# A change to a kernel

A Trainium2 kernel in raw Bass. Each change is traced through the code before it is run; then its result is given, and at the end why.

## The inputs

From the reference program:

~~~python
D_MODEL = 1024
BATCH = 1
SEQ = 256
DEPTH = 2
GRID_W = 64
CTX_LEN = 256
FNET_GROUPS = 4
FNET_GROUP_DIM = 128
FNET_WIDTH = FNET_GROUPS * FNET_GROUP_DIM
NA_HEADS = 8
NA_HEAD_DIM = 64
NA_WIDTH = NA_HEADS * NA_HEAD_DIM
NA_KH = 8
NA_KW = 16
NA_SCALE = NA_HEAD_DIM ** -0.5
MLA_HEADS = 8
MLA_Q_LORA = 256
MLA_KV_LORA = 128
MLA_NOPE_DIM = 64
MLA_ROPE_DIM = 32
MLA_V_DIM = 64
MLA_WIDTH = MLA_HEADS * MLA_V_DIM
MLA_SCALE = (MLA_NOPE_DIM + MLA_ROPE_DIM) ** -0.5
ATTN_BLOCK = 128
ROPE_BASE = 10000.0
N_BRANCH = 3
BRANCH_DIM = 512
FFN_HIDDEN = -(-8 * D_MODEL // (3 * 256)) * 256
NORM_EPS = 1e-5
DEEPNORM_ALPHA = (2 * DEPTH) ** 0.25
DEEPNORM_BETA = (8 * DEPTH) ** -0.25
IN_SIZES = (FNET_WIDTH, NA_WIDTH, NA_WIDTH, NA_WIDTH, MLA_Q_LORA, MLA_KV_LORA, MLA_ROPE_DIM, N_BRANCH * D_MODEL)
IN_DIM = int(sum(IN_SIZES))
IN_OFFSETS = [int(v) for v in np.cumsum(IN_SIZES)[:-1]]
N_MIXERS = 2
N_LAYERS_A = (DEPTH + N_MIXERS - 1) // N_MIXERS
LRU_WIDTH = D_MODEL
def setup_inputs(seed=0):
    out = dict(first_inputs(seed))
    for name, value in second_inputs(seed + 1).items():
        if name != "x":
            out[name + "_2"] = value
    return out
def setup_inputs(seed=0):
    import zlib
    import numpy as np
    out = dict(_drawn_inputs(seed))
    spreads = {}
    factors = {'c_ctx': 3.597,
     'b_mod': 3.173,
     'mla_q_norm_g': 8.0,
     'mla_kv_norm_g': 8.0,
     'w_qr': 4.685,
     'na_rpb': 8.0,
     'norm_mix_g_2': 3.459,
     'lru_b_y_2': 8.0,
     'lru_b_in_2': 6.433,
     'lru_conv_b_2': 5.9,
     'lru_b_a_2': 8.0,
     'lru_b_x_2': 8.0,
     'lru_b_out_2': 22.759,
     'norm_ffn_g_2': 3.703,
     'pool_scale_2': 4.201}
    for name, (base, spread) in spreads.items():
        noise = np.random.default_rng([zlib.crc32(name.encode()), seed]).standard_normal(out[name].shape)
        drawn = base * np.exp(spread * noise) if base else spread * noise
        out[name] = jnp.asarray(drawn.astype(out[name].dtype))
    for name, factor in factors.items():
        out[name] = (out[name] * factor).astype(out[name].dtype)
    return out
~~~

## The kernel

This version passes the check below. Parts that the changes do not touch are left out, as marked.

~~~python
from contextlib import ExitStack
import numpy as np
import concourse.bass as bass
from concourse import mybir
F32 = mybir.dt.float32
F32R = mybir.dt.float32r
ALU = mybir.AluOpType
ACT = mybir.ActivationFunctionType
AX = mybir.AxisListType
P = 128
D = 1024
KT = D // P
SEQ = 256
CTX = 256
TOK = SEQ + CTX
# ... lines 16 to 18 left out
NA_SCALE = 64 ** -0.5
MLA_SCALE = 96 ** -0.5
LN_EPS = 1e-5
RMS_EPS = 1e-6
ALPHA = 4 ** 0.25
# ... lines 24 to 26 left out
C_ID, C_COS, C_SIN, C_WIN, C_ROT, C_SEL = 0, 128, 384, 640, 704, 736
# ... lines 28 to 32 left out
VECTORS = [
    ("ln_in_g", 8), ("ln_in_b", 8), ("c", 8), ("c_ctx", 8), ("b_mod", 96), ("c_2", 8), ("b_mod_2", 96),
    ("ln1_g", 16), ("ln1_b", 16), ("ln2_g", 16), ("ln2_b", 16), ("mla_q_norm_g", 4),
    ("mla_kv_norm_g", 2), ("norm_mix_g_2", 16), ("norm_ffn_g_2", 16), ("lru_b_y_2", 8), ("lru_b_in_2", 8),
    ("lru_conv_w_2", 32), ("lru_conv_b_2", 8), ("lru_b_a_2", 8), ("lru_b_x_2", 8), ("lru_lambda_2", 8),
    ("lru_b_out_2", 8), ("pool_scale_2", 8), ("final_norm_g_2", 8),
# ... lines 39 to 69 left out
    norm = (SEQ * P) ** -0.5
    for half in range(2):
        rows = slice(half * P, half * P + P)
        at = C_DFT + 256 + half * SEQ
# ... lines 74 to 86 left out
    reciprocal = memset = matmul = transpose = dma_start = wait_ge = then_inc = mul = copy = done
    tensor_tensor_scan = done
class Counts:
    def __init__(self, eng, sems, own, dry=False):
        self.eng, self.sems, self.names, self.dry = eng, sems, own, dry
        self.start = {n: 0 for n in sems}
        self.count = {n: 0 for n in own}
        self.turn, self.stride = None, {}
        self.bank = {}
    def s(self, name):
        return self.start[name]
    def value(self, name, value):
        if self.turn is not None and self.stride.get(name):
            assert value > 0, (name, value)
            return self.turn * self.stride[name] + value
        assert value > 0 or self.dry, (name, value)
        return value
    def at(self, name, further=0):
        return self.value(name, self.start[name] + further)
    def own(self, name):
        return self.value(name, self.count[name])
    def up(self, name, by=1):
        assert name in self.names, name
        self.count[name] += by
        return self.sems[name]
# ... lines 112 to 126 left out
def build(nc, A, out, const):
# ... lines 128 to 138 left out
    X = sb("X", [P, KT, TOK])
    def pair(name, rows):
        n = rows * TOK
        both = sb(name, [P, 2 * n + 64], F32R)
        def at(shift):
            return [both[:, j * n + shift:(j + 1) * n + shift].rearrange("p (k t) -> p k t", k=rows) for j in range(2)]
# ... lines 145 to 150 left out
    SIDE = sb("SIDE", [P, KT, 512])
# ... lines 152 to 154 left out
    VEC = sb("VEC", [P, 4, P])
    MODT = sb("MODT", [P, 4, 48, 3])
    CC = sb("CC", [P, KT, 32])
    CON = sb("CON", [P, C_KEEP])
    ONES = sb("ONES", [P, P])
    MODROW = sb("MODROW", [P, 512])
    DER = sb("DER", [P, 12, KT])
# ... lines 162 to 164 left out
    def reg(name, at, shape, dt=F32):
        return sb(name, shape, dt, at=REG + 4 * at)
# ... lines 167 to 191 left out
    S1 = reg("S1", 10240, [P, TOK])
    S2 = reg("S2", 10752, [P, TOK])
    SQR = reg("SQR", 11264, [P, 2, TOK])
    MU = reg("MU", 11776, [P, TOK])
    RSTD = reg("RSTD", 12288, [P, TOK])
    VAR = reg("VAR", 12800, [P, TOK])
    NT = reg("NT", 0, [P, 2, TOK])
    A32 = reg("A32", 1024, [P, 2, TOK])
    XIN = nc.alloc_sbuf_tensor_at("XIN", [P, 4, D], F32, offset=MACC_AT)
    EARLY1, EARLY2, EARLY3 = (sb(f"EARLY{j + 1}", [P, KT, 512], at=at)
                              for j, at in enumerate((AH_AT, AL_AT, YH_AT)))
    VROWS = reg("VROWS", 8192, [P, 4, P])
# ... lines 204 to 213 left out
    PS = [stack.enter_context(nc.psum_tensor(f"ps{b}", [P, 512], F32)) for b in range(8)]
    sem = {n: stack.enter_context(nc.semaphore(n)) for names in OWN.values() for n in names}
    Y8H, Y8L = (YB[:, j * 4 * TOK + SHIFT:(j + 1) * 4 * TOK + SHIFT].rearrange("p (k n) -> p k n", k=KT) for j in range(2))
    H_IN = [(HH, HL), [h[:, :, SHIFT:SHIFT + SEQ] for h in (HH, HL)]]
    IDENT = CON[:, C_ID:C_ID + P]
# ... lines 219 to 223 left out
    place, tile_, row_ = {}, 0, 0
# ... lines 225 to 227 left out
        place[name] = (tile_, row_)
# ... lines 229 to 232 left out
    def mod(mat, chunk, v, k=None):
        if k is None:
            return MODT[:, mat, 8 * chunk:8 * chunk + 8, v]
        return MODT[:, mat, 8 * chunk + k, v:v + 1]
    wmod = [A["w_mod"][0], A["w_mod"][1], A["w_mod_2"][0], A["w_mod_2"][1]]
    bmod = [("b_mod", 0), ("b_mod", 48), ("b_mod_2", 0), ("b_mod_2", 48)]
    def rows(w):
        return w.rearrange("(k p) n -> p k n", p=P)
# ... lines 241 to 248 left out
        def __init__(self, mat, chunk, per_turn=0):
            self.mat, self.chunk, self.per_turn = mat, chunk, per_turn
        def at(self, K):
            return self.chunk if not self.per_turn or K.turn is None else K.turn * self.per_turn + self.chunk
        def sp(self, e, K, j):
            if K.s("side_rows") + j:
                e.wait_ge(sem["side_rows"], K.at("side_rows", j))
# ... lines 256 to 270 left out
                e.wait_ge(sem["side_added"], K.at("side_added", j))
# ... lines 272 to 278 left out
        def flip(self, e, K, j):
            e.wait_ge(sem["side_rows"], K.at("side_rows", j + 1))
            e.transpose(MODROW[:, :], PS[4][:, :]).then_inc(K.up("side_flipped"), 1)
        def pe_turn(self, e, K, j):
            e.wait_ge(sem["side_flipped"], K.at("side_flipped", j + 1))
# ... lines 284 to 287 left out
            e.wait_ge(sem["side_turned"], K.at("side_turned", j + 1))
# ... lines 289 to 297 left out
    class SideOnDve(Side):
        flip_at = 2
        def __init__(self, mat, chunk, per_turn=0, parts=((0, range(0, 3)), (1, range(3, KT)))):
            super().__init__(mat, chunk, per_turn)
            self.v = 0 if mat < 2 else 2
            self.parts = dict(parts)
        def pe_rows(self, e, K, j):
            pass
# ... lines 306 to 310 left out
                    e.tensor_scalar(MODROW[:, :], SIDE[:, k, :], v, None, ALU.mult).then_inc(K.up("dve_done"), 1)
                    continue
                e.wait_ge(sem["dve_done"], K.own("dve_done"))
# ... lines 314 to 316 left out
        def flip(self, e, K, j):
            e.wait_ge(sem["side_summed"], K.own("side_summed"))
            e.transpose(VAR[:, :], MODROW[:, :]).then_inc(K.up("dve_done"), 1)
            e.wait_ge(sem["dve_done"], K.own("dve_done"))
            e.tensor_reduce(SIDESUM[:, :], VAR[:, :].rearrange("p (b i) -> p b i", i=32), AX.X, ALU.add) \
                .then_inc(K.up("side_flipped"), 1)
# ... lines 323 to 325 left out
            e.wait_ge(sem["side_flipped"], K.at("side_flipped", j + 1))
# ... lines 327 to 332 left out
        def dve(self, e, K, j):
            e.wait_ge(sem["side_turned"], K.at("side_turned", j + 1))
            c = self.at(K)
            name, first = bmod[self.mat]
# ... lines 337 to 339 left out
            bias = VEC[:, t, bass.ds(4 * c + (r + first), 4)] if dyn else VEC[:, t, r + first + 4 * c:r + first + 4 * c + 4]
            e.tensor_tensor(dst, PS[5][:, 0:4], bias, ALU.add).then_inc(K.up("side_added"), 1)
    class Unit:
# ... lines 343 to 349 left out
        tokens = (0, TOK)
        nxt = None
        loaded = False
        ready = None
        hold = False
# ... lines 355 to 361 stand in the diff
            self.tokens = tokens or self.tokens
            self.offs = offs or self.offs
            self.rhs = rhs or self.rhs
# ... lines 365 to 371 stand in the diff
            return self.tokens
        def sp(self, e, K):
            if not self.loaded:
                self.load(e, K)
            if self.side:
                self.side.sp(e, K, 0)
        def load(self, e, K):
            for p in range(2):
                if K.s("products"):
                    e.wait_ge(sem["weight_low"], K.at("weight_low", 2 * p - 6))
                e.dma_start(RAW[p][:, 0:self.kt, :], self.src(K, p)).then_inc(K.up(f"pair{p}_loaded", 16), 16)
        def split_act(self, e, K, m, loads):
            p = m // 2
            e.wait_ge(sem[f"pair{p}_loaded"], K.at(f"pair{p}_loaded", 16 * loads))
            kt, o = self.kt, self.offs[m]
            e.activation(SH[:, m, 0:kt, :], RAW[p][:, 0:kt, o:o + P], ACT.Copy).then_inc(K.up("weight_high"), 1)
        def split_dve(self, e, K, m):
            p = m // 2
            e.wait_ge(sem["weight_high"], K.at("weight_high", m + 1))
            kt, o = self.kt, self.offs[m]
            e.tensor_tensor(SL[:, m, 0:kt, :], RAW[p][:, 0:kt, o:o + P], SH[:, m, 0:kt, :].bitcast(F32),
                            ALU.subtract).then_inc(K.up("weight_low"), 1)
        def order(self):
            first = 4 if self.by_k else 2 if self.late else 0
            early = 0 if self.by_k else self.kt - self.late
            steps = [(m, k) for m in range(first) for k in range(early)]
            if self.by_k:
                steps += [(m, k) for k in range(early, self.kt) for m in range(first)]
            else:
                steps += [(m, k) for m in range(first) for k in range(early, self.kt)]
# ... lines 402 to 410 stand in the diff
                    self.mid.pe(e, K)
                c0, c1 = self.wide(m)
                ps = PS[self.bank0 + m][:, 0:c1 - c0]
                xh, xl = self.moving(m, k, c0, c1)
                if k == 0:
                    e.wait_ge(sem["weight_low"], K.at("weight_low", m - 3))
                    reader, count = K.bank[self.bank0 + m]
                    e.wait_ge(sem[reader], K.value(reader, count))
                part = self.part(m, k)
                if part > waited and self.ready:
                    producer, per_k = self.ready
                    e.wait_ge(sem[producer], K.at(producer, part + 1 - self.rhs_count if per_k else 0))
# ... lines 423 to 438 left out
        def part(self, m, k):
            return k
# ... lines 441 to 470 left out
        def pool(self, e, K):
            pass
        def read_act(self, e, K, m):
# ... lines 474 to 494 stand in the diff
            if self.per_turn and K.turn is not None:
                return rows(self.w)[:, self.krow:self.krow + self.kt, bass.ds(K.turn * self.per_turn + c, 256)]
            return rows(self.w)[:, self.krow:self.krow + self.kt, c:c + 256]
    class Copied(Columns):
        read = "aaaa"
        def read_act(self, e, K, m):
            c0, c1 = self.wide(m)
            e.activation(self.dst(m), PS[m][:, 0:c1 - c0], self.func, scale=self.scale).then_inc(K.up("act_read"), 1)
# ... lines 503 to 530 left out
        def pool(self, e, K):
            for k in range(KT):
                e.wait_ge(sem["act_read"], K.at("act_read", k - 7))
                e.tensor_tensor(GI[:, k, :], GI[:, k, :], XC[:, k, :], ALU.mult).then_inc(K.up("gated_done"), 1)
        def scan(self, e, K, half):
            t = slice(4 * half, 4 * half + 4)
            e.wait_ge(sem["root_done"], K.at("root_done", 4 * half + 4))
            e.wait_ge(sem["gated_done"], K.at("gated_done", 4 * half + 4))
            e.tensor_tensor(GI[:, t, :], GI[:, t, :], LT[:, t, :], ALU.mult).then_inc(K.up("dve_done"), 1)
            e.wait_ge(sem["dve_done"], K.own("dve_done"))
# ... lines 541 to 547 left out
                e.tensor_tensor(XR[:, t, 0:SEQ], LA[:, t, :], LA[:, t, :], ALU.mult).then_inc(K.up("dve_done"), 1)
                e.wait_ge(sem["dve_done"], K.own("dve_done"))
# ... lines 550 to 580 left out
        def act(self, e, K):
            for m in range(4):
                e.wait_ge(sem["products"], K.at("products", m + 1))
                self.read_act(e, K, m)
            for m in range(4):
                self.nxt.split_act(e, K, m, 2)
# ... lines 587 to 595 left out
            e.wait_ge(sem["act_read"], K.at("act_read", -4 + m + 1))
            if self.b == 0:
                e.tensor_tensor(acc, ps, gate, ALU.mult).then_inc(K.up("dve_read"), 1)
                return
            tmp = HT[:, m % 2, c0:c1]
            e.tensor_tensor(tmp, ps, gate, ALU.mult).then_inc(K.up("dve_read"), 1)
            e.wait_ge(sem["dve_read"], K.own("dve_read"))
            e.tensor_tensor(acc, acc, tmp, ALU.add).then_inc(K.up("dve_done"), 1)
            e.wait_ge(sem["dve_done"], K.own("dve_done"))
            if self.b == 2:
                high, low = H_IN[self.layer]
                e.tensor_copy(high[:, i, c0:c1], acc).then_inc(K.up("dve_done"), 1)
                e.wait_ge(sem["dve_done"], K.own("dve_done"))
# ... lines 609 to 611 left out
        c0, c1 = tokens
        def total(t):
            e.wait_ge(sem["dve_read"], K.at("dve_read", t % 4 + 1))
# ... lines 615 to 620 left out
            e.wait_ge(sem["tile_squared"], K.at("tile_squared", t + 1 if first else t - 2))
            if t > 1:
                e.wait_ge(sem["square_added"], K.own("square_added"))
            e.tensor_tensor(S2[:, c0:c1], S2[:, c0:c1], SQR[:, t % 2, c0:c1], ALU.add).then_inc(K.up("square_added"), 1)
# ... lines 625 to 645 left out
                e.wait_ge(sem["tile_squared"], K.at("tile_squared"))
# ... lines 647 to 649 left out
        def pool(self, e, K):
            if self.stats:
                stats_pool(e, K, self.first, self.tokens, self.mean)
# ... lines 653 to 657 left out
            e.wait_ge(sem["dve_read"], K.at("dve_read", m))
            if t >= 3:
                e.wait_ge(sem["square_added"], K.at("square_added", t - 4))
            elif t == 0 and K.s("square_added"):
                e.wait_ge(sem["square_added"], K.at("square_added"))
            to = S2[:, c0:c1] if t == 0 else SQR[:, t % 2, c0:c1]
            e.activation(to, X[:, t, c0:c1], ACT.Square).then_inc(K.up("tile_squared"), 1)
# ... lines 665 to 674 left out
                e.wait_ge(sem["dve_read"], K.at("dve_read", m - 1))
# ... lines 676 to 682 left out
            e.wait_ge(sem["act_read"], K.at("act_read", j + 1))
# ... lines 684 to 717 left out
    class Norm:
# ... lines 719 to 726 left out
        def sp(self, e, K):
            pass
# ... lines 729 to 768 left out
        def dve_spread(self, e, K):
# ... lines 770 to 792 left out
            e.wait_ge(sem["root_done"], K.at("root_done", 1))
            e.reciprocal(RSTD[:, c0:c1], var).then_inc(K.up("dve_done"), 1)
        def dve(self, e, K):
            c0, c1 = self.tokens
            if self.prep:
                self.prep(e, K)
            if not self.split:
# ... lines 800 to 821 stand in the diff
                    e.tensor_copy(high[:, k, c0:c1], a).then_inc(K.up("dve_done"), 1)
# ... lines 823 to 828 stand in the diff
                e.wait_ge(sem["dve_read"], K.at("dve_read"))
                e.activation(NT[:, 1, c0:c1], X[:, KT - 1, c0:c1], ACT.Square).then_inc(K.up("last_squared"), 1)
            e.activation(SM[:, 8:9], ONES[:, 0:1], ACT.Sqrt).then_inc(K.up("act_done"), 1)
            e.wait_ge(sem["var_done"], K.at("var_done", 1))
            e.activation(VAR[:, c0:c1], VAR[:, c0:c1], ACT.Sqrt).then_inc(K.up("root_done"), 1)
        def act(self, e, K):
            c0, c1 = self.tokens
# ... lines 836 to 842 stand in the diff
                        .then_inc(K.up("x_normed"), 1)
                if self.stats:
                    if k >= 2:
                        e.wait_ge(sem["squares_added"], K.at("squares_added", k - 1))
                    e.wait_ge(sem["x_normed"], K.own("x_normed"))
                    e.activation(A32[:, k % 2, c0:c1], X[:, k, c0:c1], ACT.Square).then_inc(K.up("normed_squared"), 1)
                if self.to == "a":
                    if k >= 2:
                        e.wait_ge(sem["input_low"], K.at("input_low", k - 1))
                    src = t
# ... lines 853 to 858 stand in the diff
                        e.activation(A32[:, k % 2, c:c + SEQ], src[:, at:at + SEQ], ACT.Identity,
                                     bias=self.sh(s, k), scale=self.sc(s, k)) \
                            .then_inc(K.up("modulated" if last else "act_done"), 1)
                if self.to == "out":
# ... lines 863 to 880 stand in the diff
        pe = dve = pool = sp
    class LoadTransform(Load):
        def act(self, e, K):
            e.wait_ge(sem["x_turned"], K.at("x_turned"))
            if K.s("hidden_low"):
                e.wait_ge(sem["hidden_low"], K.at("hidden_low"))
            e.dma_start(DFT[:, 0:1280], const[:, C_DFT:C_DFT + 1280]).then_inc(K.up("constants_loaded", 16), 16)
    class LoadRpb(Load):
        def __init__(self, layer):
            self.layer = layer
        def act(self, e, K):
            e.wait_ge(sem["input_low"], K.at("input_low"))
            flat = A["na_rpb"].rearrange("l h a b -> (l h a b)")
            for r in range(2):
                first = flat.offset + self.layer * 3720 + 464 - (10 - r) * 31 - 15 - 63
                src = bass.AP(flat.tensor, first, [[1, GRID_W], [465, HEADS], [1, RPB_RUN]])
                e.dma_start(RPB[64 * r:64 * r + 64, :, :], src).then_inc(K.up("rpb_loaded", 16), 16)
    class LoadLatentWeights(Load):
        def __init__(self, layer):
            self.layer = layer
# ... lines 901 to 909 left out
        def act(self, e, K):
            e.wait_ge(sem["hidden_low"], K.at("hidden_low"))
            src = const[:, C_POOL:C_ALL].rearrange("p (g t n) -> p g t n", g=4, t=2)
            e.dma_start(MIX[:, :, :, :], src).then_inc(K.up("constants_loaded", 16), 16)
    class Fourier:
        def __init__(self, streams):
            self.streams = streams
            self.high, self.low = Y_IN[2 - streams]
        def sp(self, e, K):
            pass
# ... lines 920 to 975 left out
        def sp(self, e, K):
            pass
# ... lines 978 to 990 left out
        def __init__(self, kind, streams):
            self.kind = kind
            self.high, self.low = Y_IN[2 - streams]
            self.steps = [(s, 2 * hp + j, qt) for s in range(streams) for hp in range(HEADS // 2) for qt in range(2)
                          for j in range(2)]
            self.pairs = len(self.steps) // 4
        def sp(self, e, K):
            pass
# ... lines 999 to 1143 left out
        def __init__(self, nq):
            self.nq = nq
# ... lines 1146 to 1152 left out
        def __init__(self, layer, nq):
            self.layer, self.nq = layer, nq
# ... lines 1155 to 1198 left out
    class Latent:
        def __init__(self, layer, nq):
            self.layer, self.nq = layer, nq
        def sp(self, e, K):
            pass
# ... lines 1204 to 1251 left out
        def dve(self, e, K):
            e.wait_ge(sem["rotated_done"], K.own("rotated_done"))
            def rope(j):
# ... lines 1255 to 1262 left out
                e.tensor_tensor(q, q, t, ALU.add).then_inc(K.up("rotated_done"), 1)
                e.wait_ge(sem["rotated_done"], K.own("rotated_done"))
            for h in range(HEADS):
                e.tensor_copy(K96[64:96, h, :], KR[64:96, :]).then_inc(K.up("rotary_copied"), 1)
                e.wait_ge(sem["qkv_done"], K.at("qkv_done", 2 * h + 2))
                e.tensor_copy(K96[0:64, h, :], PS[5 + 2 * (h % 2)][0:64, :]).then_inc(K.up("keys_copied"), 1)
                if h % 2 and h > 1:
# ... lines 1270 to 1276 stand in the diff
                src = A[name].rearrange(DIMS[len(A[name].shape)]).rearrange("(n p) -> n p", p=P)
                e.dma_start(VROWS[r:r + n, t, :], src).then_inc(K.up(signal, 16), 16)
        def sp(self, e, K):
            e.dma_start(XIN[:, 0:2, :], A["x"][0].rearrange("(t p) d -> p t d", p=P)) \
                .then_inc(K.up("tokens_loaded", 16), 16)
            e.dma_start(XIN[:, 2:4, :], A["ctx"][0].rearrange("(t p) d -> p t d", p=P)) \
# ... lines 1283 to 1392 stand in the diff
            self.tiles = range(4 * half, 4 * half + 4)
            self.half, self.products = half, products
        def sp(self, e, K):
            pass
        pe = act = sp
        def pool(self, e, K):
            for j, k in enumerate(self.tiles):
                e.wait_ge(sem["scanned"], K.at("scanned", k - 7))
                e.wait_ge(sem["act_read"], K.at("act_read", j - 3))
                e.tensor_tensor(XC[:, k, :], XC[:, k, :], GB[:, k, :], ALU.mult).then_inc(K.up("gated_done"), 1)
# ... lines 1403 to 1410 left out
    class LruBias:
        def sp(self, e, K):
            pass
# ... lines 1414 to 1423 left out
        def dve(self, e, K):
            if self.tile0 == 0:
                e.memset(XR[:, :, 0:3], 0.0).then_inc(K.up("dve_done"), 1)
            super().dve(e, K)
# ... lines 1428 to 1488 left out
        def dve(self, e, K):
            for m in range(4):
                self.nxt.split_dve(e, K, m)
# ... lines 1492 to 1560 left out
        def pool(self, e, K):
            pass
# ... lines 1563 to 1573 left out
        def dve(self, e, K):
            for n in range(0, 4, 2):
                e.wait_ge(sem["x_turned"], K.at("x_turned", n + 1))
                e.tensor_copy(OUTS[:, n // 2, 0:512], PS[n][:, :]).then_inc(K.up("copied_out"), 1)
        def act(self, e, K):
            for n in range(1, 4, 2):
                e.wait_ge(sem["x_turned"], K.at("x_turned", n + 1))
                e.activation(OUTS[:, n // 2, 512:1024], PS[n][:, :], ACT.Copy).then_inc(K.up("act_done"), 1)
# ... lines 1582 to 1588 left out
    class LruConst:
        def sp(self, e, K):
            pass
        pe = pool = sp
        def dve(self, e, K):
# ... lines 1594 to 1612 left out
            st(e.tensor_scalar(DER[:, 6, :], z, 8.0, None, ALU.mult))
            e.tensor_scalar(DER[:, 7, :], z, -8.0, None, ALU.mult).then_inc(K.up("lambda_done"), 1)
            e.wait_ge(sem["lambda_done"], K.own("lambda_done"))
# ... lines 1616 to 1630 stand in the diff
            e.wait_ge(sem["side_added"], K.own("side_added"))
            for s in range(streams):
                e.tensor_scalar(DER[:, 4 + s, :], mod(mat, chunk, s), 1.0, None, ALU.add).then_inc(K.up("dve_done"), 1)
                e.wait_ge(sem["dve_done"], K.own("dve_done"))
        return f
    def prep_rms(gname, row, mat, chunk_sc):
        def f(e, K):
            e.wait_ge(sem["side_added"], K.own("side_added"))
            e.scalar_tensor_tensor(out=DER[:, 2, :], in0=mod(mat, chunk_sc, 2), scalar=1.0,
                                   in1=vec(gname, row, 8), op0=ALU.add, op1=ALU.mult).then_inc(K.up("dve_done"), 1)
            e.wait_ge(sem["dve_done"], K.own("dve_done"))
# ... lines 1642 to 1646 left out
    seq = []
    wi = [A["w_in"][l] for l in range(2)]
# ... lines 1649 to 1655 left out
    def up_gated(l, tokens, col, h0, per, side, by_k=False):
        return UpGated(by_k=by_k, rhs=A_IN[l], layer=l, tokens=tokens, col=col, h0=h0, per_turn=per, side=side, ready=("input_low", True))
# ... lines 1658 to 1664 stand in the diff
        tok = (0, N)
        it = sides(l)
# ... lines 1667 to 1680 stand in the diff
        seq.append(Features(w=wi[l], rhs=A_IN[l], cols=(0, 256), tokens=tok, side=next_side(it), dst=lambda m, N=N: FT[:, m, 0:N]))
        seq.append(Values(w=wi[l], rhs=A_IN[l], cols=(1536, 1792), side=next_side(it)))
        def gate(b, half, side=True):
# ... lines 1684 to 1698 left out
        for half in range(2):
            seq.append(Residual(w=A["w_out"][l], cols=(half * 512, half * 512 + 256), tokens=tok, rhs=H_IN[l],
                                ready=("hidden_low", True), late=4 if half == 0 else 0, side=next_side(it), tile0=4 * half, first=half == 0,
                                scale=lambda s, i: DER[:, 4 + s, i:i + 1], prep=prep_gain(l, 2, streams) if half == 0 else None))
        seq.append(Norm(tokens=tok, home=l, g=lambda k: DER[:, 0, k:k + 1], b=lambda k: DER[:, 1, k:k + 1],
                        sc=lambda s, k: DER[:, 2 + s, k:k + 1], sh=lambda s, k, l=l: mod(l, 3, s, k),
                        prep=prep_ln("ln1_g", "ln1_b", 8 * l, ALPHA, l, 4, streams)))
        assert next(it, None) is None, "a modulation chunk has no place"
        def down(krow, kt, half, per, side, last):
            return Down(rhs=H_IN[l], w=A["w_ffn_down"][l], cols=(half * 512, half * 512 + 256), tokens=tok, krow=krow, kt=kt,
                        rhs_count=kt, per_turn=per, side=side, tile0=4 * half, first=half == 0, stats=last, late=0 if half else 2,
                        scale=lambda s, i: DER[:, 4 + s, i:i + 1],
# ... lines 1711 to 1729 left out
    def mlp(layer):
        w1, w2 = A["ffn_w1_2"][layer], A["ffn_w2_2"][layer]
        def part(base, per, first, last=False):
            units = [UpSquared(rhs=A_IN[1], by_k=first and u == 0, w=w1, cols=(base * P + 512 * u, base * P + 512 * u + 256), per_turn=per * P, h0=4 * u,
                               ready=("input_low", True)) for u in range(2)]
            units += [Down(rhs=H_IN[1], w=w2, cols=(half * 512, half * 512 + 256), tokens=lat, krow=base, kt=8, per_turn=per,
                           tile0=4 * half, first=half == 0, stats=last, mean=False, rhs_count=8,
                           late=0 if half else 4,
                           scale=lambda s, i: mod(2 + layer, 5, 2, i)) for half in range(2)]
# ... lines 1739 to 1750 left out
    seq += [Residual(w=A["lru_w_out_2"][0], cols=(half * 512, half * 512 + 256), tokens=lat, tile0=4 * half,
                     first=half == 0, mean=False, folded=half == 0, rhs=(Y8H, Y8L), ready=("hidden_low", True),
                     late=0 if half else 4, scale=lambda s, i: mod(2, 2, 2, i)) for half in range(2)]
# ... lines 1754 to 1761 left out
    groups = []
    for s in seq:
        if isinstance(s, tuple):
            groups.append((s[1], s[2]) if s[0] == "loop" else (1, s[1]))
        else:
            groups.append((1, [s]))
# ... lines 1768 to 1774 stand in the diff
    return {"sp": section.sp, "act": section.act, "dve": section.dve, "pe": section.pe, "pool": section.pool}[engine]
def after_turns(bank, begin, stride, turns):
    return {b: (reader, v + stride[reader] * (turns - 1) if v > begin[reader] else v)
            for b, (reader, v) in bank.items()}
def count_signals(groups, sems):
# ... lines 1780 to 1859 left out
~~~

## The check

Each version is built for the chip and then run in the instruction-level simulator with its race detector on. The run must end, and the outputs must be finite and agree with the reference within bounds. A version can fail by a data race, a semaphore race, a deadlock, NaN or inf, wrong values, a read of memory that it has not written, or a refusal by the build. The simulator fills memory that was never written with NaN and refuses most reads of bytes that still belong to an earlier tile.

## Change 1, to the kernel above

~~~diff
--- before.py
+++ after.py
@@ -355,7 +355,7 @@
         def __init__(self, w=None, cols=None, tokens=None, offs=None, rhs=None, rhs_count=KT, side=None, ready=None,
                      dst=None, func=None, scale=1.0, layer=0, col=0, h0=0, krow=0, kt=None, per_turn=0, tile0=0, b=0,
                      half=0, u=0, first=True, stats=None, mean=True, folded=False, prep=None,
-                     by_k=False, late=0):
+                     by_k=False, late=0, rows_at=0):
             self.w, self.cols, self.rhs_count, self.side, self.dst, self.scale = w, cols, rhs_count, side, dst, scale
             self.layer, self.col, self.h0, self.krow, self.per_turn, self.tile0 = layer, col, h0, krow, per_turn, tile0
             self.b, self.half, self.u, self.first, self.mean, self.folded, self.prep = b, half, u, first, mean, folded, prep
@@ -365,7 +365,7 @@
             self.ready = ready or self.ready
             self.func = func or self.func
             self.kt = kt or self.kt
-            self.by_k, self.late = by_k, late
+            self.by_k, self.late, self.rows_at = by_k, late, rows_at
             if stats is not None:
                 self.stats = stats
         def wide(self, m):
@@ -402,9 +402,9 @@
             return steps + [(m, k) for m in range(first, 4) for k in range(self.kt)]
         def pe(self, e, K):
             waited = -1
-            if self.side and self.by_k:
-                self.side.pe_rows(e, K, 0)
             for m, k in self.order():
+                if self.side and self.by_k and (m, k) == (0, self.rows_at):
+                    self.side.pe_rows(e, K, 0)
                 if self.side and (m, k) == (3, 0) and not self.by_k:
                     self.side.pe_rows(e, K, 0)
                 if self.mid and (m, k) == (2, 0):
@@ -474,21 +474,6 @@
             pass
         def read_dve(self, e, K, m):
             pass
-    class First:
-        def __init__(self, unit):
-            self.unit = unit
-            unit.loaded = True
-        def sp(self, e, K):
-            self.unit.load(e, K)
-        def pe(self, e, K):
-            pass
-        pool = pe
-        def act(self, e, K):
-            for m in range(4):
-                self.unit.split_act(e, K, m, 1)
-        def dve(self, e, K):
-            for m in range(4):
-                self.unit.split_dve(e, K, m)
     class Columns(Unit):
         def src(self, K, p):
             c = self.cols[p]
@@ -800,22 +785,11 @@
                 self.dve_spread(e, K)
             e.wait_ge(sem["dve_done"], K.own("dve_done"))
             high, low = A_IN[self.home]
-            def centre(k):
-                t = NT[:, k % 2, c0:c1]
-                if k >= 2:
-                    r = "x_normed" if self.write_x or self.to != "a" else "modulated"
-                    e.wait_ge(sem[r], K.at(r, k - 1))
-                if self.mean:
-                    if k >= 2 or self.split:
-                        e.tensor_tensor(t, X[:, k, c0:c1], MU[:, c0:c1], ALU.subtract).then_inc(K.up("dve_done"), 1)
-                        e.wait_ge(sem["dve_done"], K.own("dve_done"))
-                    e.tensor_tensor(t, t, RSTD[:, c0:c1], ALU.mult).then_inc(K.up("centred"), 1)
-                else:
-                    e.tensor_tensor(t, X[:, k, c0:c1], RSTD[:, c0:c1], ALU.mult).then_inc(K.up("centred"), 1)
-            centre(0)
+            if not self.split:
+                self.centre(e, K, 0)
             for k in range(KT):
-                if k + 1 < KT:
-                    centre(k + 1)
+                if k + 1 < KT and (k or not self.split):
+                    self.centre(e, K, k + 1)
                 if self.to == "a":
                     e.wait_ge(sem["modulated"], K.at("modulated", k + 1))
                     a = A32[:, k % 2, c0:c1]
@@ -823,6 +797,19 @@
                     e.wait_ge(sem["dve_done"], K.own("dve_done"))
                     e.tensor_tensor(low[:, k, c0:c1], a, high[:, k, c0:c1].bitcast(F32), ALU.subtract) \
                         .then_inc(K.up("input_low"), 1)
+        def centre(self, e, K, k):
+            c0, c1 = self.tokens
+            t = NT[:, k % 2, c0:c1]
+            if k >= 2:
+                r = "x_normed" if self.write_x or self.to != "a" else "modulated"
+                e.wait_ge(sem[r], K.at(r, k - 1))
+            if self.mean:
+                if k >= 2 or self.split:
+                    e.tensor_tensor(t, X[:, k, c0:c1], MU[:, c0:c1], ALU.subtract).then_inc(K.up("dve_done"), 1)
+                    e.wait_ge(sem["dve_done"], K.own("dve_done"))
+                e.tensor_tensor(t, t, RSTD[:, c0:c1], ALU.mult).then_inc(K.up("centred"), 1)
+            else:
+                e.tensor_tensor(t, X[:, k, c0:c1], RSTD[:, c0:c1], ALU.mult).then_inc(K.up("centred"), 1)
         def act_root(self, e, K):
             c0, c1 = self.tokens
             if not self.split and not self.summed and not self.paired:
@@ -836,7 +823,7 @@
             if not self.split:
                 self.act_root(e, K)
             for k in range(KT):
-                e.wait_ge(sem["centred"], K.at("centred", k + 1))
+                e.wait_ge(sem["centred"], K.at("centred", k - 1 if self.split else k + 1))
                 t = NT[:, k % 2, c0:c1]
                 if self.write_x:
                     e.activation(X[:, k, c0:c1], t, ACT.Identity, bias=self.b(k), scale=self.g(k)) \
@@ -853,6 +840,8 @@
                     if self.write_x:
                         e.wait_ge(sem["x_normed"], K.own("x_normed"))
                         src = X[:, k, c0:c1]
+                    if self.split and k == 0:
+                        e.wait_ge(sem["dve_done"], K.at("dve_done", 2))
                     for s, c in enumerate(range(c0, c1, SEQ)):
                         last = c + SEQ == c1
                         at = c - c0
@@ -863,18 +852,6 @@
                     e.activation(OUTT[:, k, :], t, ACT.Copy, scale=self.g(k)).then_inc(K.up("x_normed"), 1)
         def pool(self, e, K):
             pass
-    class Spread:
-        def __init__(self, norm):
-            self.norm = norm
-        def sp(self, e, K):
-            pass
-        pool = sp
-        def pe(self, e, K):
-            self.norm.pe_sums(e, K)
-        def act(self, e, K):
-            self.norm.act_root(e, K)
-        def dve(self, e, K):
-            self.norm.dve_spread(e, K)
     class Load:
         def sp(self, e, K):
             pass
@@ -1270,7 +1247,12 @@
                     rope(h // 2 - 1)
             rope(3)
     SM_ROPE = reg("ROPE_T", 11264, [P, 2, SEQ])
-    class Start:
+    class Opening:
+        ROWS = (4, 3)
+        places = (SIDE, EARLY1, EARLY2, EARLY3)
+        def __init__(self, unit, norm):
+            self.unit, self.norm = unit, norm
+            unit.loaded = True
         def vectors(self, e, K, names, signal):
             for name, n in names:
                 t, r = place[name]
@@ -1283,110 +1265,131 @@
                 .then_inc(K.up("tokens_loaded", 16), 16)
             e.wait_ge(sem["dve_done"], K.at("dve_done", 1))
             self.vectors(e, K, VECTORS[13:], "vectors_loaded")
+            self.unit.load(e, K)
+            for j in range(4):
+                e.dma_start(self.places[j][:, :, :], rows(wmod[0])[:, :, j * 512:(j + 1) * 512]) \
+                    .then_inc(K.up(f"chunk{j}_loaded", 16), 16)
         def act(self, e, K):
             e.dma_start(CON[:, :], const[:, 0:C_KEEP]).then_inc(K.up("constants_loaded", 16), 16)
             e.wait_ge(sem["dve_done"], K.at("dve_done", 1))
             self.vectors(e, K, VECTORS[:13], "constants_loaded")
             for k in range(KT):
-                e.wait_ge(sem["dve_read"], K.at("dve_read", k + 1))
-                if k >= 2:
-                    e.wait_ge(sem["dve_done"], K.at("dve_done", 4 + 2 * k - 3))
-                e.activation(NT[:, k % 2, :], X[:, k, :], ACT.Square).then_inc(K.up("act_done"), 1)
+                e.wait_ge(sem["x_turned"], K.at("x_turned", k + 1))
+                e.activation(X[:, k, :], PS[k % 4][:, :], ACT.Copy).then_inc(K.up("act_read"), 1)
+                if k >= 3:
+                    e.wait_ge(sem["square_added"], K.at("square_added", k - 2))
+                to = NT[:, k % 2, :] if k else S2[:, :]
+                e.activation(to, PS[k % 4][:, :], ACT.Square).then_inc(K.up("tile_squared"), 1)
             e.wait_ge(sem["copied_out"], K.at("copied_out", 1))
             for v, name in enumerate(("c", "c_ctx", "c_2")):
                 e.activation(CC[:, :, v], vec(name, 0, 8), ACT.Silu).then_inc(K.up("silu_done"), 1)
+            for m in range(4):
+                self.unit.split_act(e, K, m, 1)
+            self.norm.act_root(e, K)
+        def pool(self, e, K):
+            for k in range(1, KT):
+                e.wait_ge(sem["tile_squared"], K.at("tile_squared", k + 1))
+                if k > 1:
+                    e.wait_ge(sem["square_added"], K.own("square_added"))
+                e.tensor_tensor(S2[:, :], S2[:, :], NT[:, k % 2, :], ALU.add).then_inc(K.up("square_added"), 1)
         def dve(self, e, K):
             e.memset(VROWS[:, :, :], 0.0).then_inc(K.up("dve_done"), 1)
             e.memset(ONES[:, :], 1.0).then_inc(K.up("dve_done"), 1)
             e.memset(SM[:, :], 0.0).then_inc(K.up("dve_done"), 1)
             e.memset(CC[:, :, :], 0.0).then_inc(K.up("dve_done"), 1)
-            def add(k):
+            for k in range(KT):
+                e.wait_ge(sem["x_turned"], K.at("x_turned", k + 1))
                 if k:
-                    e.wait_ge(sem["dve_done"], K.own("dve_done"))
-                e.wait_ge(sem["dve_read"], K.at("dve_read", k + 1))
-                if k:
-                    e.tensor_tensor(S1[:, :], S1[:, :], X[:, k, :], ALU.add).then_inc(K.up("dve_done"), 1)
+                    e.wait_ge(sem["dve_read"], K.own("dve_read"))
+                    e.tensor_tensor(S1[:, :], S1[:, :], PS[k % 4][:, :], ALU.add).then_inc(K.up("dve_read"), 1)
                 else:
-                    e.tensor_copy(S1[:, :], X[:, k, :]).then_inc(K.up("dve_done"), 1)
-                e.wait_ge(sem["act_done"], K.at("act_done", k + 1))
-                square = NT[:, k % 2, :]
-                if k:
-                    e.tensor_tensor(S2[:, :], S2[:, :], square, ALU.add).then_inc(K.up("dve_done"), 1)
-                else:
-                    e.tensor_copy(S2[:, :], square).then_inc(K.up("dve_done"), 1)
-            for k in range(KT + 1):
-                if k < KT:
-                    e.wait_ge(sem["x_turned"], K.at("x_turned", k + 1))
-                    e.tensor_copy(X[:, k, :], PS[k % 4][:, :]).then_inc(K.up("dve_read"), 1)
-                if k:
-                    add(k - 1)
+                    e.tensor_copy(S1[:, :], PS[k % 4][:, :]).then_inc(K.up("dve_read"), 1)
             e.wait_ge(sem["vectors_turned"], K.at("vectors_turned", 1))
-            e.tensor_copy(VEC[:, :, :], PS[6][:, :].rearrange("p (t r) -> p t r", t=4)).then_inc(K.up("copied_out"), 1)
+            e.tensor_copy(VEC[:, :, :], PS[5][:, :].rearrange("p (t r) -> p t r", t=4)).then_inc(K.up("copied_out"), 1)
+            e.wait_ge(sem["copied_out"], K.own("copied_out"))
+            prep_gains("ln_in_g", "ln_in_b", 0, ALPHA)(e, K)
+            name, first = bmod[0]
+            t, r = place[name]
+            def flip(j):
+                e.wait_ge(sem["side_rows"], K.at("side_rows", j + 1))
+                e.transpose(MODROW[:, :], PS[self.ROWS[j % 2]][:, :]).then_inc(K.up("side_flipped"), 1)
+            def add(j):
+                e.wait_ge(sem["side_turned"], K.at("side_turned", j + 1))
+                bias = VEC[:, t, r + first + 4 * j:r + first + 4 * j + 4].unsqueeze(2).to_broadcast([P, 4, 3])
+                e.tensor_tensor(MODT[:, 0, 4 * j:4 * j + 4, :], PS[5][:, 0:12].rearrange("p (q v) -> p q v", v=3), bias,
+                                ALU.add).then_inc(K.up("side_added"), 1)
+            flip(0)
+            self.unit.split_dve(e, K, 0)
+            add(0)
+            e.wait_ge(sem["sums_done"], K.at("sums_done", 1))
+            e.tensor_scalar(MU[:, :], PS[6][:, :], 1.0 / D, None, ALU.mult).then_inc(K.up("dve_done"), 1)
+            e.wait_ge(sem["dve_done"], K.own("dve_done"))
+            e.tensor_tensor(VAR[:, :], MU[:, :], MU[:, :], ALU.mult).then_inc(K.up("dve_done"), 1)
+            e.wait_ge(sem["dve_done"], K.own("dve_done"))
+            e.scalar_tensor_tensor(out=VAR[:, :], in0=PS[7][:, :], scalar=1.0 / D, in1=VAR[:, :], op0=ALU.mult,
+                                   op1=ALU.subtract).then_inc(K.up("dve_done"), 1)
+            e.wait_ge(sem["dve_done"], K.own("dve_done"))
+            e.tensor_scalar(VAR[:, :], VAR[:, :], 0.0, LN_EPS, ALU.max, ALU.add).then_inc(K.up("var_done"), 1)
+            flip(1)
+            self.unit.split_dve(e, K, 1)
+            add(1)
+            e.wait_ge(sem["root_done"], K.at("root_done", 1))
+            e.reciprocal(RSTD[:, :], VAR[:, :]).then_inc(K.up("dve_done"), 1)
+            flip(2)
+            self.unit.split_dve(e, K, 2)
+            add(2)
+            self.unit.split_dve(e, K, 3)
+            e.wait_ge(sem["dve_done"], K.own("dve_done"))
+            self.norm.centre(e, K, 0)
+            self.norm.centre(e, K, 1)
+            flip(3)
+            add(3)
         def pe(self, e, K):
             e.wait_ge(sem["constants_loaded"], 16 * 14)
             e.wait_ge(sem["tokens_loaded"], 32)
             for k in range(KT):
+                if k == 4:
+                    e.wait_ge(sem["vectors_loaded"], K.at("vectors_loaded", 16 * len(VECTORS[13:])))
+                    for t in range(4):
+                        ins = e.transpose(PS[5][:, t * P:(t + 1) * P], VROWS[:, t, :], IDENT)
+                    ins.then_inc(K.up("vectors_turned"), 1)
                 if k >= 4:
                     e.wait_ge(sem["dve_read"], K.at("dve_read", k - 3))
+                    e.wait_ge(sem["tile_squared"], K.at("tile_squared", k - 3))
                 for t in range(4):
                     ins = e.transpose(PS[k % 4][:, t * P:(t + 1) * P], XIN[:, t, k * P:(k + 1) * P], IDENT)
                 ins.then_inc(K.up("x_turned"), 1)
-            e.wait_ge(sem["vectors_loaded"], K.at("vectors_loaded", 16 * len(VECTORS[13:])))
-            for t in range(4):
-                ins = e.transpose(PS[6][:, t * P:(t + 1) * P], VROWS[:, t, :], IDENT)
-            ins.then_inc(K.up("vectors_turned"), 1)
-            for b in range(4):
-                K.bank[b] = ("dve_read", K.s("dve_read") + 5 + b)
-            for b in range(4, 8):
-                K.bank[b] = ("copied_out", K.s("copied_out") + 1)
-        def pool(self, e, K):
-            pass
-    class EarlySides:
-        places = (SIDE, EARLY1, EARLY2, EARLY3)
-        def sp(self, e, K):
-            for j in range(4):
-                e.dma_start(self.places[j][:, :, :], rows(wmod[0])[:, :, j * 512:(j + 1) * 512]) \
-                    .then_inc(K.up(f"chunk{j}_loaded", 16), 16)
-        def act(self, e, K):
-            pass
-        def dve(self, e, K):
-            e.wait_ge(sem["copied_out"], K.own("copied_out"))
-            name, first = bmod[0]
-            t, r = place[name]
-            for j in range(4):
-                e.wait_ge(sem["side_rows"], K.at("side_rows", j + 1))
-                e.transpose(MODROW[:, :], PS[4 + 2 * (j % 2)][:, :]).then_inc(K.up("side_flipped"), 1)
-                e.wait_ge(sem["side_turned"], K.at("side_turned", j + 1))
-                bias = VEC[:, t, r + first + 4 * j:r + first + 4 * j + 4].unsqueeze(2).to_broadcast([P, 4, 3])
-                e.tensor_tensor(MODT[:, 0, 4 * j:4 * j + 4, :], PS[5][:, 0:12].rearrange("p (q v) -> p q v", v=3), bias,
-                                ALU.add).then_inc(K.up("side_added"), 1)
-        def pe(self, e, K):
-            e.wait_ge(sem["silu_done"], K.at("silu_done"))
-            for b in range(4, 7):
-                reader, count = K.bank[b]
-                e.wait_ge(sem[reader], K.value(reader, count))
             def rows_of(j):
                 e.wait_ge(sem[f"chunk{j}_loaded"], 16)
                 if j >= 2:
                     e.wait_ge(sem["side_flipped"], K.at("side_flipped", j - 1))
                 for k in range(KT):
                     g = k % 4
-                    ins = e.matmul(PS[4 + 2 * (j % 2)][32 * g:32 * g + 32, :], CC[:, k, :], self.places[j][:, k, :],
+                    ins = e.matmul(PS[self.ROWS[j % 2]][32 * g:32 * g + 32, :], CC[:, k, :], self.places[j][:, k, :],
                                    start=k < 4, stop=k >= 4)
                 ins.then_inc(K.up("side_rows"), 1)
-            rows_of(0)
-            for j in range(4):
-                if j < 3:
-                    rows_of(j + 1)
+            def turn(j):
                 e.wait_ge(sem["side_flipped"], K.at("side_flipped", j + 1))
                 if j:
                     e.wait_ge(sem["side_added"], K.at("side_added", j))
                 gather_flipped(e).then_inc(K.up("side_turned"), 1)
-            for b in (4, 6):
-                K.bank[b] = ("side_flipped", K.s("side_flipped") + 4)
+            e.wait_ge(sem["dve_read"], K.at("dve_read", KT))
+            e.matmul(PS[6][:, :], ONES[:, :], S1[:, :], start=True, stop=True)
+            e.wait_ge(sem["silu_done"], K.at("silu_done", 3))
+            rows_of(0)
+            e.wait_ge(sem["square_added"], K.at("square_added", KT - 1))
+            e.matmul(PS[7][:, :], ONES[:, :], S2[:, :], start=True, stop=True).then_inc(K.up("sums_done"), 1)
+            turn(0)
+            for j in range(1, 4):
+                rows_of(j)
+                turn(j)
+            for b in range(3):
+                K.bank[b] = ("tile_squared", K.s("tile_squared") + KT)
+            for j in (2, 3):
+                K.bank[self.ROWS[j % 2]] = ("side_flipped", K.s("side_flipped") + j + 1)
             K.bank[5] = ("side_added", K.s("side_added") + 4)
-        def pool(self, e, K):
-            pass
+            for b in (6, 7):
+                K.bank[b] = ("var_done", K.s("var_done") + 1)
     DIMS = {1: "a -> a", 2: "a b -> (a b)", 3: "a b c -> (a b c)"}
     class LruOut:
         def __init__(self, half, products):
@@ -1616,15 +1619,25 @@
         def act(self, e, K):
             e.wait_ge(sem["lambda_done"], K.at("lambda_done", 1))
             e.activation(DER[:, 8, :], DER[:, 8, :], ACT.Exp, scale=-1.0).then_inc(K.up("silu_done"), 1)
-    def prep_ln(gname, bname, row, alpha, mat, chunk_sc, streams):
+    def prep_gains(gname, bname, row, alpha):
         def f(e, K):
             e.tensor_scalar(DER[:, 0, :], vec(gname, row, 8), alpha, None, ALU.mult).then_inc(K.up("dve_done"), 1)
             e.tensor_scalar(DER[:, 1, :], vec(bname, row, 8), alpha, None, ALU.mult).then_inc(K.up("dve_done"), 1)
-            if mat is not None:
-                e.wait_ge(sem["side_added"], K.own("side_added"))
-                for s in range(streams):
-                    e.tensor_scalar(DER[:, 2 + s, :], mod(mat, chunk_sc, s), 1.0, 1.0 / alpha, ALU.add, ALU.mult) \
-                        .then_inc(K.up("dve_done"), 1)
+        return f
+    def prep_scales(alpha, mat, chunk_sc, streams):
+        def f(e, K):
+            e.wait_ge(sem["side_added"], K.own("side_added"))
+            for s in range(streams):
+                e.tensor_scalar(DER[:, 2 + s, :], mod(mat, chunk_sc, s), 1.0, 1.0 / alpha, ALU.add, ALU.mult) \
+                    .then_inc(K.up("dve_done"), 1)
+        return f
+    def prep_ln(gname, bname, row, alpha, mat, chunk_sc, streams):
+        parts = [prep_gains(gname, bname, row, alpha)]
+        if mat is not None:
+            parts.append(prep_scales(alpha, mat, chunk_sc, streams))
+        def f(e, K):
+            for part in parts:
+                part(e, K)
         return f
     def prep_gain(mat, chunk, streams):
         def f(e, K):
@@ -1658,7 +1671,6 @@
     def next_side(it):
         s = next(it, None)
         return Side(*s) if s else None
-    seq.append(Start())
     for l in range(2):
         N = TOK if l == 0 else SEQ
         streams = N // SEQ
@@ -1667,14 +1679,12 @@
         if l == 0:
             norm = Norm(tokens=tok, g=lambda k: DER[:, 0, k:k + 1], b=lambda k: DER[:, 1, k:k + 1], split=True, home=0,
                         sc=lambda s, k: DER[:, 2 + s, k:k + 1], sh=lambda s, k: mod(0, 0, s, k),
-                        prep=prep_ln("ln_in_g", "ln_in_b", 0, ALPHA, 0, 1, 2))
-            seq += [Spread(norm), EarlySides(), norm]
-        seq += [LoadTransform(), LoadRpb(l)]
-        first = Copied(w=wi[l], rhs=A_IN[l], cols=(512, 768), tokens=tok, side=next_side(it), scale=NA_SCALE,
+                        prep=prep_scales(ALPHA, 0, 1, 2))
+        first = Copied(rows_at=6 if l == 0 else 0, w=wi[l], rhs=A_IN[l], cols=(512, 768), tokens=tok, side=next_side(it), scale=NA_SCALE,
                        ready=("input_low", True), by_k=True, dst=lambda m, N=N: NQ[:, m, 0:N])
-        seq += [first, Bias()]
         if l == 0:
-            first_unit = first
+            seq += [Opening(first, norm), norm]
+        seq += [LoadTransform(), LoadRpb(l), first, Bias()]
         seq.append(Copied(w=wi[l], rhs=A_IN[l], cols=(1024, 1280), side=next_side(it), dst=lambda m: NK[:, m, :]))
         if l == 1:
             seq.append(LruConst())
@@ -1768,7 +1778,6 @@
     units = [s for turns, g in groups for s in g if isinstance(s, Unit)]
     for a, b in zip(units, units[1:]):
         a.nxt = b
-    groups.insert(2, (1, [First(first_unit)]))
     write_programs(groups, sem, nc, stack)
 ENGINES = ("sp", "act", "dve", "pe", "pool")
 def program_of(section, engine):
~~~

### Trace

1. Hunks in order.
- Unit gets `rows_at`. `pe` issues `side.pe_rows` at `(0, rows_at)` for by_k units.
- `First` goes. Its RAW load and SH/SL splits move into `Opening`.
- `centre` becomes a method of Norm. With `split`, tiles 0 and 1 (NT, `centred`) run in `Opening`. `Norm.act` uses `k - 1` and a new `dve_done` wait.
- `Spread`, `Start` and `EarlySides` merge into `Opening`. ACT copies PS0-3 to X and squares into S2/NT, Pool adds into S2, and DVE sums S1 from PSUM. VROWS turn into PS5, sums go to PS6/7, and side rows go to PS4/PS3.
- `prep_ln` is split into gains and scales. The seq is reordered, and the group insert goes.

2. Bank reuse for k=0..7. PE at k=4 rewrites PS0 after `dve_read` ≥ 1 and `tile_squared` ≥ 1. ACT runs Copy then Square on that bank, and ScalarE is strict FIFO, so the Square's increment covers the Copy. At k=7 both waits are 4, which covers tile 3 in PS3. These waits close both readers.

3. Square buffers. k=0 goes to S2, k=1 to NT1, k=2 to NT0. k=3 rewrites NT1 after `square_added` ≥ 1, and Pool's first add (k=1) read NT1. k=4 needs 2, and the k=2 add is the second. k=7 needs 5, the k=5 add. Pool's first add waits for `tile_squared` ≥ 2, so S2 holds tile 0. Each later add waits on its own count. Both Pool inputs are SBUF.

4. Could ACT and DVE meet in one bank? Both wait for `x_turned` ≥ k+1, then ACT reads `PS[k % 4]` twice while DVE reads it once. Nothing orders them, and the old code had only DVE there. The Trainium skill's PSUM page counts ScalarE-read with VectorE-read on one bank × quadrant as a collision on silicon. Neither access writes, so no bytes differ by order. Whether the simulator's detector reports read against read is not shown. This stays the open exposure.

5. S1. DVE k=0 copies, and k≥1 waits for its own `dve_read`. PE waits for `dve_read` 8, then reads S1 into PS6. ONES was memset earlier on DVE, before those increments. The S2 sum waits for `square_added` 7. `sums_done` sits on the PS7 matmul, and matmuls complete in program order, so it covers PS6 too.

6. Vector turn. At k=4 PE waits for all `vectors_loaded`, plus the 14 `constants_loaded` transfers at the top (1 + 13). PS5 has no earlier user. DVE copies it after its eight tile reads and increments `copied_out`. ACT's Silu waits for `copied_out` 1, and PE's `rows_of(0)` waits for `silu_done` 3. The DVE memset of CC is earlier than `copied_out`. No cycle: besides the loads, PE's tile loop needs only dve_read and tile_squared.

7. Side pipeline. Rows 0 go to PS4. Turn 0 waits for `side_flipped` 1 and writes PS5, whose VEC read is finished by then. Rows 1 go to PS3, last read at k=7. PE already saw `dve_read` 8, and `square_added` 7 implies `tile_squared` 8, so both readers are done. Rows 2 wait for `side_flipped` 1 (PS4), rows 3 for 2 (PS3). Turn 3 needs `side_added` 3. DVE overwrites MODROW in flip(1) after add(0) waited for `side_turned` 1, so the gather has read it. The same alternation holds through flip(3).

8. Could DVE and PE block each other? DVE order: flip0, split0, add0, sums_done, var, flip1, split1, add1, root_done, and so on. PE order: S1 sum, rows0, S2 sum, turn0, rows1, turn1. The S2 sum needs only Pool. split0 needs `weight_high` 1 from ACT, which comes after Silu and needs `pair0_loaded`. ACT reaches `act_root` after four splits that wait on no DVE step. `var_done` needs only split0 and add0 on DVE. All progress.

9. Do the earlier SH writes hit live data? ACT now splits before the root. `copied_out` 1 already implies that all x tiles and VROWS were turned. S1, S2 and NT, among others, may still be live. Lines placing SH/SL are left out. Other units' `nxt.split_act` runs in the same groups as statistics in S1/S2, and the results of the old split outlived Norm's uses of NT, so separate space is implied. The RAW load has the same SP position as before, after vectors, with no wait because `K.s("products")` is 0.

10. Statistics. MU is waited for before the square. VAR is waited for before both further steps, and `var_done` releases ACT's root. The reciprocal waits for `root_done`. Before `centre(0)` DVE waits for its own `dve_done`, which covers RSTD. X was written by ACT before `root_done`, so X reads follow. NT was last read by Pool before `sums_done`. Each VectorE instruction here has at most one PSUM tensor.

11. Norm with split. The start of `centred` is 2. ACT at k=0 waits for 1, k=1 for 2, k=2 for 3, k=7 for 8. In the DVE loop k=0 centres nothing, k=1 centres 2, k=6 centres 7, giving eight in all. `centre(2)` waits for `x_normed` 1 before NT0 is rewritten. ACT k=0 needs no input_low, and at k=2 it needs `input_low` 1, which DVE produces at k=0. No cycle.

12. DER. Gains 0/1 are written in `Opening` after the `copied_out` wait, and their `dve_done` is waited for before `centred`. Scales 2/3 are Norm's first two `dve_done` increments (streams 2), and ACT waits for `K.at("dve_done", 2)` before modulating tile 0. `prep_scales` waits for `side_added` 4, so the MODT shift is ready too. Later tiles follow on the same engine.

13. EARLY buffers alias AH, AL and YH. Norm's first `high` write comes after DVE's add(3), hence after `side_turned` 4 and after rows 3 was read. This closes the alias.

14. Bank handover. PS0-2 use `tile_squared` 8, with `dve_read` 8 already seen by PE. PS3 gets `side_flipped` 4 (j=3), PS4 gets 3 (j=2), PS5 gets `side_added` 4, and PS6/7 get `var_done` 1, after both DVE reads. Later statistics use start-relative counts. Their t=0 branch now waits for `square_added` 7, already met.

15. `rows_at=6`: by_k order holds (0,6) once, and the unit's own matmuls there need `input_low` 7 from Norm. `pe_turn`'s place is left out. Other units issue rows as late as (3,0), so the turn lies later than that. SIDE's refill waits for `side_rows` 4. l=1 keeps (0,0).

16. Names. The shown `stats_pool` and Unit code already raise `square_added` on Pool and `tile_squared` on ACT. The OWN entry for `sums_done` is left out, and that code is unchanged. `prep_gains` is defined before the programs are written. No `first_unit` use is shown.

17. Every write-to-read path traced is ordered. The riskiest new access is the concurrent ACT and DVE read of `PS[k % 4]`. No line separates the two, but both only read, and PE's two waits protect the overwrite. The early NT use is closed by `sums_done` behind `square_added` 7. The forecast is a pass, with a reported bank conflict as the main alternative.

Verdict before the run: it passes the check (chance of passing: 74 in 100).

### Result

The version failed with a data race.

~~~text
PsumBankConflict: PSUM bank conflict (core 0): Activation READ(ps0) and the earlier DVE READ(ps0) both use PSUM bank 0, partitions 0-31, and nothing orders them: the earlier instruction is DVE instruction #5 and engine Activation is only synchronized with DVE instructions through #1.
Prior Instruction I-4012 : DVE TensorCopy wait:S[x_turned]>=1 out=[dt.float32@S1_89_set:[[512, 128], [1, 512]]] in=[dt.float32@ps0_set:[[512, 128], [1, 512]]]  update:S[dve_read]++1
Current Instruction I-1006 : ACT Activation wait:S[x_turned]>=1 out=[dt.float32@X_49_set:[[4096, 128], [1, 512]]] in=[dt.float32@ps0_set:[[512, 128], [1, 512]], 0, 1, 0] func=ActivationFunctionType.Copy  update:S[act_read]++1
~~~

## Trying a fix

Step 4 left this exposure open: ACT's `ACT.Copy` and DVE's first S1 `tensor_copy` both read `ps0` after `x_turned` ≥ 1. DVE #5 follows four memsets; ACT knows only #1, through `dve_done`. A repair that keeps both engines reading the bank must order both ACT reads of each tile against DVE's, for all eight tiles.

~~~diff
--- before.py
+++ after.py
@@ -1300,4 +1300,5 @@
             for k in range(KT):
                 e.wait_ge(sem["x_turned"], K.at("x_turned", k + 1))
+                e.wait_ge(sem["tile_squared"], K.at("tile_squared", k + 1))
                 if k:
                     e.wait_ge(sem["dve_read"], K.own("dve_read"))
~~~

`tile_squared` k+1 follows both ACT reads of tile k, so DVE reads the bank after them. ACT's next read of that bank waits for `x_turned` k+5, which PE raises after `dve_read` k+1, so the reverse order is closed too. ACT's squares wait only for PE and Pool, Pool never waits for DVE here, and PE's `dve_read` wait is for the tile four earlier, so no cycle arises. The main risk is a second fault, such as the unseen place of `pe_turn` against `rows_at=6`. Chance of passing: 80 in 100.

The patched version passed the check.

The run confirms that ordering the two readers removes the conflict and that no second fault appears; the patched version was not run on a chip. The patch cures the fault for all eight tiles, and S1 is still summed from PSUM. It gives up the overlap of DVE's read with ACT's Copy and Square of the same tile. DVE's `x_turned` wait is now redundant, as is PE's `tile_squared` wait.

## Why change 1 failed

The Trainium skill's PSUM page decides the case: two engines on one bank × quadrant need an order between them even when both only read. Before the change, `Start` had DVE as the only reader of `PS[k % 4]`, and ACT squared `X` after `dve_read`. On a chip, overlapping reads would raise `PSUM_COLLISION`, status 1004, with wrong data for most colliding readers.

The trace in hindsight. Step 4 found the pair and recalled that the PSUM page counts two reads as a collision, then discounted it: "Neither access writes, so no bytes differ by order." That reasoning fits a memory race but not a bank collision, where the page measured wrong data for colliding readers. What the detector reports was not shown before the run, but the page's measurement was ground enough to treat the pair as a fault. Step 17 repeated the discount, "both only read", and forecast a pass despite writing that no line separates the two.

Step 2 holds: PE's two waits order its overwrite after each reader of the bank, which is a separate question from ordering the two readers of one tile against each other. Step 15 rests on the unseen place of `pe_turn`; the run met no fault there.

To carry over. When a change lets a second engine access a PSUM bank × quadrant, look for waits that order the two accesses, directly or through a third engine. A shared wait on the producer does not order two readers, and ScalarE with VectorE on one bank × quadrant can collide even read against read when the accesses overlap in time.
